# A change to a kernel

A Trainium2 kernel in Tile. Each change is traced through the code before it is run; then its result is given, and at the end why.

## The inputs

From the reference program:

~~~python
D_MODEL = 2048
BATCH = 1
SEQ = 512
DEPTH = 2
GRID_W = 64
CTX_LEN = 256
EPS = 1e-6
ROPE_BASE = 10000.0
CHUNK = 64
Q_BLOCK = 128
RET_HEADS = 4
RET_HD = 128
D_RET = RET_HEADS * RET_HD
GDN_HEADS = 4
GDN_HD = 128
D_GDN = GDN_HEADS * GDN_HD
GDN_CONV = 5
MLA_HEADS = 8
MLA_NOPE = 128
MLA_ROPE = 64
MLA_VD = 128
MLA_Q_RANK = 768
MLA_KV_RANK = 512
D_MLA = MLA_HEADS * MLA_VD
MLA_SCALE = (MLA_NOPE + MLA_ROPE) ** -0.5
D_MIX = D_RET + D_GDN + D_MLA
IN_SPLITS = (D_RET, D_RET, D_RET, D_RET,
             D_GDN, D_GDN, D_GDN, D_GDN, 2 * GDN_HEADS, 2 * GDN_HEADS,
             MLA_Q_RANK, MLA_KV_RANK, MLA_ROPE, D_MLA)
D_IN = sum(IN_SPLITS)
kernel_name = 'hybrid_ret_gdn_mla_prefix_dit'
_drawn_inputs = setup_inputs
def setup_inputs(seed: int = 0) -> dict:
    key = jax.random.key(seed)
    ks = jax.random.split(key, 20)
    f32 = jnp.float32
    def normal(k, shape, scale):
        return jax.random.normal(k, shape, f32) * scale
    def gain(k, shape):
        return 1.0 + 0.02 * jax.random.normal(k, shape, f32)
    base_decay = jnp.log(1.0 - 2.0 ** (-5.0 - jnp.arange(RET_HEADS, dtype=f32)))
    ret_log_decay = base_decay * jnp.exp(0.1 * jax.random.normal(ks[8], (DEPTH, 2, RET_HEADS), f32))
    dt = jnp.exp(jax.random.uniform(ks[10], (DEPTH, 2, GDN_HEADS), f32, math.log(1e-3), math.log(1e-1)))
    gdn_dt_bias = dt + jnp.log(-jnp.expm1(-dt))
    gdn_a_log = jnp.log(jax.random.uniform(ks[11], (DEPTH, 2, GDN_HEADS), f32, 1.0, 16.0))
    return {
        'x': normal(ks[0], (BATCH, SEQ, D_MODEL), 1.0),
        'c': normal(ks[1], (BATCH, D_MODEL), 1.0),
        'ctx': normal(ks[2], (BATCH, CTX_LEN, D_MODEL), 1.0),
        'c_ctx': normal(ks[3], (D_MODEL,), 1.0),
        'ada_w': normal(ks[4], (DEPTH, D_MODEL, 3 * D_MODEL), 0.5 * D_MODEL ** -0.5),
        'ada_b': normal(ks[5], (DEPTH, 3 * D_MODEL), 0.02),
        'norm_w': gain(ks[6], (DEPTH, D_MODEL)),
        'w_in': normal(ks[7], (DEPTH, D_MODEL, D_IN), D_MODEL ** -0.5),
        'ret_log_decay': ret_log_decay,
        'ret_norm_w': gain(ks[9], (DEPTH, RET_HD)),
        'gdn_conv_w': normal(ks[12], (DEPTH, GDN_CONV, 3 * D_GDN), GDN_CONV ** -0.5),
        'gdn_a_log': gdn_a_log,
        'gdn_dt_bias': gdn_dt_bias,
        'gdn_norm_w': gain(ks[13], (DEPTH, GDN_HD)),
        'mla_q_norm_w': gain(ks[14], (DEPTH, MLA_Q_RANK)),
        'mla_w_qb': normal(ks[15], (DEPTH, MLA_Q_RANK, MLA_HEADS * (MLA_NOPE + MLA_ROPE)), MLA_Q_RANK ** -0.5),
        'mla_kv_norm_w': gain(ks[16], (DEPTH, MLA_KV_RANK)),
        'mla_w_kvb': normal(ks[17], (DEPTH, MLA_KV_RANK, MLA_HEADS * (MLA_NOPE + MLA_VD)), MLA_KV_RANK ** -0.5),
        'w_out': normal(ks[18], (DEPTH, D_MIX, D_MODEL), D_MIX ** -0.5),
        'final_norm_w': gain(ks[19], (D_MODEL,)),
    }
def setup_inputs(seed=0):
    import zlib
    import numpy as np
    out = dict(_drawn_inputs(seed))
    spreads = {}
    factors = {'ada_b': 2.975,
     'norm_w': 8.0,
     'ret_norm_w': 8.0,
     'gdn_norm_w': 8.0,
     'mla_q_norm_w': 8.0,
     'mla_w_qb': 4.093,
     'mla_kv_norm_w': 8.0,
     'final_norm_w': 2.916}
    for name, (base, spread) in spreads.items():
        noise = np.random.default_rng([zlib.crc32(name.encode()), seed]).standard_normal(out[name].shape)
        drawn = base * np.exp(spread * noise) if base else spread * noise
        out[name] = __import__('jax').numpy.asarray(drawn.astype(out[name].dtype))
    for name, factor in factors.items():
        out[name] = (out[name] * factor).astype(out[name].dtype)
    return out
~~~

## The kernel

This version passes the check below. Parts that the changes do not touch are left out, as marked.

~~~python
import math
from contextlib import ExitStack
import numpy as np
import concourse.bass as bass
import concourse.tile as tile
from concourse import mybir
from concourse._compat import with_exitstack
F32 = mybir.dt.float32
F32R = mybir.dt.float32r
F16 = mybir.dt.float16
AF = mybir.ActivationFunctionType
ALU = mybir.AluOpType
# ... lines 13 to 15 left out
P = 128
DM = 2048
NL = 512
NX = 256
NT = NL + NX
DEPTH = 2
KD = DM // P
EPS = 1e-6
GRID_W = 64
ROPE_BASE = 10000.0
HD = 128
C_RET = 0
C_GDN = 2048
C_AB = 4096
C_CQ = 4112
C_CKV = 4880
C_KR = 5392
C_MG = 5456
NCH = 6
NLEV = 7
LOW = 20000
def _rope_tables(dim):
    rows = NL // GRID_W
    row = np.repeat(np.arange(rows), GRID_W).astype(np.float32)
    col = np.tile(np.arange(GRID_W), rows).astype(np.float32)
    q = dim // 4
# ... lines 42 to 78 stand in the diff
    blocks.append(sel)
    cst = np.concatenate(blocks, axis=1).astype(np.float32)
# ... lines 81 to 88 left out
    rope = np.concatenate([cos_r, sin_r], axis=1).astype(np.float32)
    ropem = np.concatenate([np.tile(cos_m, (2, 1)), np.tile(sin_m, (2, 1))], axis=1).astype(np.float32)
# ... lines 91 to 101 left out
):
    nc = tc.nc
    V, S, G, T = nc.vector, nc.scalar, nc.gpsimd, nc.tensor
    dma = nc.sync.dma_start
# ... lines 106 to 111 stand in the diff
        return ps.tile([P, 512], F32, name=name, tag="z", bufs=3)
    def pm(name="m"):
        return ps.tile([P, 1024], F32, name=name, tag="m", bufs=2)
    def pc(name="ch"):
# ... lines 116 to 130 stand in the diff
    V.memset(one1, 1.0)
    ident16 = const.tile([P, P], F16, name="ident16")
    V.tensor_copy(ident16, ident)
# ... lines 134 to 176 stand in the diff
        raw = wp.tile([P, 8, P], F32, name="raw", tag="raw", bufs=2)
        for ap, c0, ncol in segs:
            dma(out=raw[:, :n, c0:c0 + ncol],
                in_=ap[k0 * P:(k0 + n) * P].rearrange("(k p) c -> p k c", p=P))
        out_ = []
        for q0 in range(0, n, 4):
            q = min(4, n - q0)
            wh = wp.tile([P, 4, P], F32R, name="wh", tag="wh", bufs=3)
            wl = wp.tile([P, 4, P], F32R, name="wl", tag="wl", bufs=3)
            split(wh[:, :q, :m], wl[:, :q, :m], raw[:, q0:q0 + q, :m])
            out_ += [(wh[:, j, :m], wl[:, j, :m]) for j in range(q)]
        return out_
    def pmm(ws, xs, k0, nk, m, zl, zc):
        for j, (wh, wl) in enumerate(ws):
            k = k0 + j
            xh, xl = xs[k]
            for w, xx, first, last in ((wh, xh, True, False), (wh, xl, False, False), (wl, xh, False, True)):
                st, sp = first and k == 0, last and k == nk - 1
                T.matmul(zl[:m], lhsT=w, rhs=xx[:, NX:], start=st, stop=sp)
                if zc is not None:
                    T.matmul(zc[:m, :NX], lhsT=w, rhs=xx[:, :NX], start=st, stop=sp)
    def proj(segs, xs, m, need_ctx, ticks=False):
        nk = len(xs)
        zl = pz("zl")
        zc = pz("zc") if need_ctx else None
        for k0 in range(0, nk, 8):
            n = min(8, nk - k0)
            pmm(load_w(segs, k0, n, m), xs, k0, nk, m, zl, zc)
# ... lines 205 to 220 stand in the diff
            S.activation(out=dst[:m, 0:NX], in_=zc[:m, :NX], func=AF.Copy, scale=scale)
    def rsqrt(v, y, t):
        S.activation(out=y, in_=v, func=AF.Ln)
        S.activation(out=y, in_=y, func=AF.Exp, scale=-0.5)
        S.activation(out=t, in_=y, func=AF.Square)
        V.tensor_tensor(out=t, in0=t, in1=v, op=ALU.mult)
        V.tensor_scalar(out=t, in0=t, scalar1=-0.5, scalar2=1.5, op0=ALU.mult, op1=ALU.add)
        V.tensor_tensor(out=v, in0=y, in1=t, op=ALU.mult)
    def colsum(sq, lo):
        m = pm("ss")
        T.matmul(m[:, :NL], lhsT=ones, rhs=sq[:, NX:NT], start=True, stop=True)
# ... lines 232 to 238 stand in the diff
            V.tensor_scalar(out=v[:, :NX], in0=m[:, NL:NT], scalar1=inv, scalar2=EPS, op0=ALU.mult, op1=ALU.add)
        rsqrt(v[:, lo:NT], y[:, lo:NT], t[:, lo:NT])
        return v
    def sigmoid(e, src):
        S.activation(out=e, in_=src, func=AF.Abs)
        S.activation(out=e, in_=e, func=AF.Exp, scale=-1.0)
        S.activation(out=e, in_=e, func=AF.Ln, bias=one1[:e.shape[0]])
        V.scalar_tensor_tensor(out=e, in0=src, scalar=0.0, in1=e, op0=ALU.min, op1=ALU.subtract)
        S.activation(out=e, in_=e, func=AF.Exp)
    def silu_mul(dst, src, e):
        sigmoid(e, src)
        V.tensor_tensor(out=dst, in0=src, in1=e, op=ALU.mult)
    gate_d = [[dr.tile([P, NT], F32, name=f"gate_d{l}_{j}") for j in range(16)] for l in range(DEPTH)]
    mix_d = [[dr.tile([P, NT], F32, name=f"mix_d{l}_{j}") for j in range(16)] for l in range(DEPTH)]
    x_d = [[dr.tile([P, NT], F32, name=f"x_d{l}_{j}") for j in range(KD)] for l in range(DEPTH)]
    cq_d = [[dr.tile([P, NT], F32, name=f"cq_d{l}_{j}") for j in range(10)] for l in range(DEPTH)]
    rs_d = [[dr.tile([P, NT], F32, name=f"rs_d{l}_{j}") for j in range(2)] for l in range(DEPTH)]
    kr_d = [dr.tile([64, NT], F32, name=f"kr_d{l}") for l in range(DEPTH)]
    cs32 = const.tile([P, KD, 32], F32, name="cs32")
# ... lines 258 to 268 stand in the diff
            T.matmul(q[:, 2 * j:2 * j + 2], lhsT=e[:, j * P:(j + 1) * P], rhs=sel, start=True, stop=True)
        V.tensor_tensor(out=ada_t[l][:, n0:n0 + n, :],
                        in0=q[:, :2 * n].rearrange("p (a b) -> p a b", b=2),
                        in1=par[l, 0][:, n0:n0 + n].unsqueeze(2).to_broadcast([P, n, 2]), op=ALU.add)
        if 16 <= n0 < 32:
            k0 = n0 - 16
            V.tensor_scalar(out=s1[l][:, k0:k0 + n, :], in0=ada_t[l][:, n0:n0 + n, :],
                            scalar1=1.0, scalar2=None, op0=ALU.add)
            V.tensor_tensor(out=s1[l][:, k0:k0 + n, :], in0=s1[l][:, k0:k0 + n, :],
                            in1=par[l, 0][:, 48 + k0:48 + k0 + n].unsqueeze(2).to_broadcast([P, n, 2]), op=ALU.mult)
# ... lines 279 to 292 stand in the diff
        dma(out=raw, in_=ada_w[l, qd * 512:(qd + 1) * 512, s * 256:(s + 1) * 256].rearrange("(k p) c -> p k c", p=P))
        z = pz("ada")
        for g in range(4):
# ... lines 296 to 326 stand in the diff
        hh, hl = lslot(f"hh{k}"), lslot(f"hl{k}")
# ... lines 328 to 385 stand in the diff
                zl, zc = proj_in(l, (c0), hs, lo_ctx)
                z, e = ev("gz"), ev("ge")
# ... lines 388 to 391 left out
            accs = {}
            def latent(c0, j, need_ctx):
                kind = 0 if j < 6 else 1
                zl, zc = proj_in(l, (c0), hs, need_ctx)
                e = ev("ce")
# ... lines 397 to 415 stand in the diff
                dma(out=g[:, lo:NT], in_=gate_d[l][j][:, lo:])
                V.tensor_tensor(out=o[:, lo:], in0=o[:, lo:], in1=g[:, lo:NT], op=ALU.mult)
                dma(out=mix_d[l][j][:, lo:], in_=o[:, lo:])
            def kr_ab():
                zl, zc = proj_in(l, C_KR, hs, True)
# ... lines 421 to 466 left out
            def conv_in(dst, c0, grp, need_ctx):
# ... lines 468 to 482 left out
                e = mk("ce")
                silu_mul(dst[:, lo:NT], y[:, lo:NT], e[:, lo:NT])
# ... lines 485 to 491 stand in the diff
                g, be, gcol, egl, ekd, nbe = gs
                qT = pt("qT")
                qlo = NX if last else 0
# ... lines 495 to 513 left out
                for d in range(2):
# ... lines 515 to 534 left out
                    m = pm("qkp")
                    for n in qch:
# ... lines 537 to 543 stand in the diff
                        T.matmul(m[:, sl], lhsT=kT[:, sl], rhs=kT[:, sl], start=True, stop=True)
                    for n in range(NCH):
# ... lines 546 to 585 left out
                    for _ in range(2):
                        m = pm("rp")
# ... lines 588 to 594 stand in the diff
                            sl = slice(n * P, (n + 1) * P)
                            T.matmul(m[:, sl], lhsT=X[:, sl], rhs=R[:, sl], start=True, stop=True)
# ... lines 597 to 601 left out
                    for n in order:
                        sl = slice(n * P, (n + 1) * P)
                        p_ = pc("chain")
                        if St is None:
# ... lines 606 to 626 stand in the diff
                                V.scalar_tensor_tensor(out=S2, in0=St, scalar=egl[:, n, cl:cl + 1],
                                                       in1=p_[:, 2 * P:3 * P], op0=ALU.mult, op1=ALU.add)
# ... lines 629 to 639 left out
            def ret_head(h):
                qlo = NX if last else 0
                pq = []
                for which in range(2):
                    need = which == 1 or not last
                    lo = 0 if need else NX
# ... lines 646 to 657 stand in the diff
                    split(hi[:, lo:], lo_[:, lo:], z[:, lo:])
                    pq.append((hi, lo_))
                (qh, ql), (kh, kl) = pq
                zl, zc = proj_in(l, (C_RET + 1024 + h * P), hs, True)
# ... lines 662 to 664 left out
                for n in range(NCH):
                    T.transpose(m[:, n * P:(n + 1) * P], z[:, n * P:(n + 1) * P], ident)
                vh, vl = pt("vh", F32R), pt("vl", F32R)
# ... lines 668 to 674 stand in the diff
                    V.tensor_scalar(out=tb[:, o:o + 448], in0=dl[:, :448], scalar1=0.0, scalar2=la, op0=ALU.max, op1=ALU.mult)
# ... lines 676 to 718 left out
            fill = [lambda j=j: gate(C_RET + 1536 + j * P, j) for j in range(4)]
# ... lines 720 to 749 stand in the diff
            for j in range(10):
                kind = 0 if j < 6 else 1
# ... lines 752 to 756 left out
                hi, lo_ = lslot("ch"), lslot("cl")
                split(hi[:, lo:], lo_[:, lo:], t[:, lo:])
# ... lines 759 to 775 stand in the diff
            ropes = {}
            def up(h):
                if h % 2 == 0:
                    segs = [(wq[:, (h + e) * 192 + 128:(h + e) * 192 + 192], 64 * e, 64) for e in range(2)]
                    zl, zc = proj(segs, cq, P, not last)
# ... lines 781 to 788 stand in the diff
                for seg, xs, need in ((wq[:, h * 192:h * 192 + P], cq, not last), (wkv[:, h * 256:h * 256 + P], ckv, True),
                                      (wkv[:, h * 256 + P:h * 256 + 2 * P], ckv, True)):
                    zl, zc = proj([(seg, 0, P)], xs, P, need)
# ... lines 792 to 815 left out
            def softmax(src, dst):
                mx, sm_, rc = sm("mx", [P, 1]), sm("sm_", [P, 1]), sm("rc", [P, 1])
                V.tensor_reduce(out=mx, in_=src, op=ALU.max, axis=AX.X)
                V.tensor_scalar(out=mx, in0=mx, scalar1=-SC, scalar2=None, op0=ALU.mult)
                S.activation(out=dst, in_=src, func=AF.Exp, bias=mx, scale=SC, accum_out=sm_)
                V.reciprocal(rc, sm_)
# ... lines 822 to 835 stand in the diff
                for j in range(NCH):
                    so = 512 + j * P if j < 2 else (j - 2) * P
# ... lines 838 to 845 stand in the diff
                        T.matmul(acc, lhsT=a[:, sl], rhs=b, start=j == 0 and n == 0, stop=j == NCH - 1 and n == 2)
                V.tensor_tensor(out=res[:, NX:], in0=acc, in1=g[:, NX:], op=ALU.mult)
                if not last:
# ... lines 849 to 855 stand in the diff
                    for j in range(2):
# ... lines 857 to 864 stand in the diff
                        sl = slice(j * P, (j + 1) * P)
                        js = slice(256 * j, 256 * j + 256)
# ... lines 867 to 925 stand in the diff
_OUTS = [((1, 512, 2048), 'float32')]
def kernel(**inputs):
# ... lines 928 to 935 left out
    for name, a in feed.items():
        arrays[f"in_{name}_dram"] = a
        args.append(nc.dram_tensor(f"in_{name}_dram", a.shape, _mybir.dt.from_np(a.dtype), kind="ExternalInput").ap())
    for i, (shape, dtype) in enumerate(_OUTS):
        dt = _mybir.dt.from_np(np.dtype(dtype))
        args.append(nc.dram_tensor(f"out_{i}_dram", shape, dt, kind="ExternalOutput").ap())
# ... lines 942 to 946 left out
~~~

## The check

Each version is built for the chip and then run in the instruction-level simulator with its race detector on. The run must end, and the outputs must be finite and agree with the reference within bounds. A version can fail by a data race, a semaphore race, a deadlock, NaN or inf, wrong values, a read of memory that it has not written, or a refusal by the build. The simulator fills memory that was never written with NaN and refuses most reads of bytes that still belong to an earlier tile. Tile gives a tile its slot at its first write; tiles of one tag take their slots in the order in which the code first writes them, while other ready work may be reordered; a deadlock over slots is found when the kernel is built.

## Change 1, to the kernel above

~~~diff
--- before.py
+++ after.py
@@ -42,37 +42,27 @@
     inv = (np.float32(ROPE_BASE) ** (-np.arange(q, dtype=np.float32) / np.float32(q))).astype(np.float32)
     cos = np.zeros((dim, NL), np.float32)
     sin = np.zeros((dim, NL), np.float32)
-    perm = np.zeros((dim, dim), np.float32)
     for half, pos in enumerate((row, col)):
         ang = inv[:, None] * pos[None, :]
         for part in range(2):
             o = half * 2 * q + part * q
             cos[o:o + q] = np.cos(ang)
-            sin[o:o + q] = np.sin(ang)
-        o = half * 2 * q
-        for j in range(q):
-            perm[o + q + j, o + j] = -1.0
-            perm[o + j, o + q + j] = 1.0
-    return cos, sin, perm
+            sin[o:o + q] = np.sin(ang) * (1.0 if part else -1.0)
+    return cos, sin
 def _consts():
     i = np.arange(P)
     r, c = i[:, None], i[None, :]
     big = np.float32(1e30)
     blocks = [np.eye(P)]
-    cos_r, sin_r, perm_r = _rope_tables(HD)
-    cos_m, sin_m, perm_m = _rope_tables(64)
-    blocks.append(perm_r)
-    pm = np.zeros((P, P))
-    pm[:64, :64] = perm_m
-    pm[64:, 64:] = perm_m
-    blocks.append(pm)
+    cos_r, sin_r = _rope_tables(HD)
+    cos_m, sin_m = _rope_tables(64)
     blocks.append((r <= c) * 1.0)
     blocks.append((r >= c) * 1.0)
     blocks.append(np.where(c >= r, 0.0, -big))
     blocks.append(np.where(c <= r, 0.0, -big))
     blocks.append(np.where(c < r, 0.0, big))
     blocks.append(np.where(c > r, 0.0, big))
-    sel = np.zeros((P, P))
+    sel = np.zeros((P, 2))
     for g in range(4):
         for j in range(2):
             sel[32 * g + j, j] = 1.0
@@ -106,6 +96,7 @@
     const = ctx.enter_context(tc.tile_pool(name="const", bufs=1))
     lp = ctx.enter_context(tc.tile_pool(name="lp", bufs=32))
     wp = ctx.enter_context(tc.tile_pool(name="wp", bufs=2))
+    wk = ctx.enter_context(tc.tile_pool(name="wk", bufs=1))
     ps = ctx.enter_context(tc.tile_pool(name="ps", bufs=1, space=PSUM))
     dr = ctx.enter_context(tc.tile_pool(name="dr", bufs=1, space=DRAM))
     def pz(name="z"):
@@ -116,15 +107,28 @@
         return ps.tile([P, 512], F32, name=name, tag="ch", bufs=1)
     def lslot(name):
         return lp.tile([P, NT], F32R, name=name, tag="L")
+    BUFS = {"t": 4, "ev": 3, "p": 6, "d": 4, "xr": 1, "lacc": 1}
+    def w_(tag, name, dt=F32):
+        return wk.tile([P, NT], dt, name=name, tag=tag, bufs=BUFS[tag])
+    mk = lambda name: w_("t", name)
+    ev = lambda name: w_("ev", name)
+    def abuf(name, n):
+        return wk.tile([P, 1024], F32, name=name, tag="a", bufs=1)[:, :n]
+    def hbuf(name, n, dt):
+        t = wk.tile([P, 2048 // mybir.dt.size(dt)], dt, name=name, tag="h", bufs=5)
+        return t[:, :n]
+    XTAGS = ["ev"] * 3 + ["a", "xr", "lacc"] + ["d"] * 4 + ["p"] * 6
+    def xtile(k):
+        return abuf(f"xt{k}", NT) if XTAGS[k] == "a" else w_(XTAGS[k], f"xt{k}")
     S.preload_act_table_set("natural_log_exp_and_others")
-    cst = const.tile([P, 10 * P], F32, name="cst")
+    cst = const.tile([P, 7 * P + 2], F32, name="cst")
     dma(out=cst, in_=k_cst)
     blk = lambda j: cst[:, j * P:(j + 1) * P]
-    ident, rot_r, rot_m = blk(0), blk(1), blk(2)
-    gmask = (blk(3), blk(4))
-    neg_t = (blk(5), blk(6))
-    pos_s = (blk(7), blk(8))
-    sel = cst[:, 9 * P:9 * P + 2]
+    ident = blk(0)
+    gmask = (blk(1), blk(2))
+    neg_t = (blk(3), blk(4))
+    pos_s = (blk(5), blk(6))
+    sel = cst[:, 7 * P:7 * P + 2]
     ones = const.tile([P, P], F32, name="ones")
     V.memset(ones, 1.0)
     one1 = const.tile([P, 1], F32, name="one1")
@@ -134,43 +138,37 @@
     lev16 = const.tile([P, 2, NLEV, P], F16, name="lev16")
     def bc_rows(name, src, n):
         t = const.tile([P, n], F32, name=name)
-        dma(out=t, in_=src.partition_broadcast(P))
+        G.dma_start(out=t, in_=src.partition_broadcast(P))
         return t
     ld_b = bc_rows("ld_b", ret_log_decay.rearrange("l d h -> (l d h)"), 16)
     al_b = bc_rows("al_b", gdn_a_log.rearrange("l d h -> (l d h)"), 16)
     dt_b = bc_rows("dt_b", gdn_dt_bias.rearrange("l d h -> (l d h)"), 16)
     ngx = const.tile([P, 16], F32, name="ngx")
-    S.activation(out=ngx, in_=al_b, func=AF.Exp)
-    V.tensor_scalar(out=ngx, in0=ngx, scalar1=-1.0, scalar2=None, op0=ALU.mult)
     par = {}
-    def load_params(pool):
-        rows = lambda ap: ap.rearrange("(n p) -> n p", p=P)
-        for l in range(DEPTH):
-            for half in range(2):
-                st = pool.tile([P, P], F32, name="pst", tag="pst", bufs=1)
-                V.memset(st, 0.0)
-                if half == 0:
-                    dma(out=st[0:48], in_=rows(ada_b[l]))
-                    dma(out=st[48:64], in_=rows(norm_w[l]))
-                    dma(out=st[64:80], in_=rows(final_norm_w))
-                    dma(out=st[80:96], in_=rows(c[0]))
-                    dma(out=st[96:112], in_=rows(c_ctx))
-                else:
-                    for j in range(5):
-                        dma(out=st[12 * j:12 * j + 12], in_=rows(gdn_conv_w[l, j]))
-                    dma(out=st[60:66], in_=rows(mla_q_norm_w[l]))
-                    dma(out=st[66:70], in_=rows(mla_kv_norm_w[l]))
-                    dma(out=st[70:71], in_=rows(ret_norm_w[l]))
-                    dma(out=st[71:72], in_=rows(gdn_norm_w[l]))
-                p_ = pc("pst_ps")
-                T.transpose(p_[:, :P], st, ident)
-                d = const.tile([P, P], F32, name=f"par{l}{half}")
-                V.tensor_copy(d, p_[:, :P])
-                par[l, half] = d
+    rows = lambda ap: ap.rearrange("(n p) -> n p", p=P)
+    def col_params(parts, n, name):
+        st = mk("pst")
+        V.memset(st[:, :P], 0.0)
+        o = 0
+        for ap in parts:
+            r = ap.shape[0] // P
+            G.dma_start(out=st[o:o + r, :P], in_=rows(ap))
+            o += r
+        p_ = pz("pst_ps")
+        T.transpose(p_[:, :P], st[:, :P], ident)
+        d = const.tile([P, n], F32, name=name)
+        V.tensor_copy(d, p_[:, :n])
+        return d
+    def load_params(l):
+        par[l, 0] = col_params([ada_b[l], norm_w[l], final_norm_w], 80, f"par{l}0")
+        par[l, 1] = col_params([gdn_conv_w[l, j] for j in range(5)] +
+                               [mla_q_norm_w[l], mla_kv_norm_w[l], ret_norm_w[l], gdn_norm_w[l]], 72, f"par{l}1")
     def split(hi, lo, src):
         S.copy(hi, src)
         V.tensor_tensor(out=lo, in0=src, in1=hi.bitcast(F32), op=ALU.subtract)
-    def load_w(segs, k0, n, m):
+    def load_w(segs, k0, n, m, first=True):
+        if not first:
+            return load_w_(segs, k0, n, m)
         with tc.high_priority():
             return load_w_(segs, k0, n, m)
     def load_w_(segs, k0, n, m):
@@ -205,16 +203,29 @@
             if ticks:
                 tick()
         return zl, zc
-    first_segs = [[(w_in[0][:, C_KR:C_KR + 64], 0, 64), (w_in[0][:, C_AB:C_AB + 16], 64, 16)],
-                  [(w_in[0][:, C_GDN:C_GDN + P], 0, P)], [(w_in[0][:, C_GDN + 512:C_GDN + 512 + P], 0, P)]]
+    FIRST = (C_KR, C_GDN, C_GDN + 512)
     ready = {}
+    def in_segs(l, c0):
+        if c0 == C_KR:
+            return [(w_in[l][:, C_KR:C_KR + 64], 0, 64), (w_in[l][:, C_AB:C_AB + 16], 64, 16)], 80
+        return [(w_in[l][:, c0:c0 + P], 0, P)], P
+    def first_groups(l, produce):
+        hs = []
+        za, zb = pm("f1"), pm("f2")
+        zs = [(pz("zl"), pz("zc")), (za[:, :512], za[:, 512:] if l < DEPTH - 1 else None), (zb[:, :512], zb[:, 512:])]
+        for qd in range(4):
+            hs += produce(qd)
+            for c0, (zl, zc) in zip(FIRST, zs):
+                segs, m = in_segs(l, c0)
+                pmm(load_w(segs, 4 * qd, 4, m, False), hs, 4 * qd, KD, m, zl, zc)
+        for c0, z in zip(FIRST, zs):
+            ready[l, c0] = z
+        return hs
     def proj_in(l, c0, hs, need_ctx):
-        if l == 0 and c0 in ready:
-            return ready.pop(c0)
-        if c0 == C_KR:
-            segs = [(w_in[l][:, C_KR:C_KR + 64], 0, 64), (w_in[l][:, C_AB:C_AB + 16], 64, 16)]
-            return proj(segs, hs, 80, need_ctx, True)
-        return proj([(w_in[l][:, c0:c0 + P], 0, P)], hs, P, need_ctx, True)
+        if (l, c0) in ready:
+            return ready.pop((l, c0))
+        segs, m = in_segs(l, c0)
+        return proj(segs, hs, m, need_ctx, True)
     def evac(dst, zl, zc, m=P, scale=1.0):
         S.activation(out=dst[:m, NX:NT], in_=zl[:m], func=AF.Copy, scale=scale)
         if zc is not None:
@@ -232,7 +243,7 @@
         if lo == 0:
             T.matmul(m[:, NL:NT], lhsT=ones, rhs=sq[:, :NX], start=True, stop=True)
         return m
-    def rstd_from(m, mk, lo, inv):
+    def rstd_from(m, lo, inv):
         v, y, t = mk("rv"), mk("ry"), mk("rt")
         V.tensor_scalar(out=v[:, NX:NT], in0=m[:, :NL], scalar1=inv, scalar2=EPS, op0=ALU.mult, op1=ALU.add)
         if lo == 0:
@@ -258,11 +269,11 @@
     ada_t = [const.tile([P, 48, 2], F32, name=f"ada_t{l}") for l in range(DEPTH)]
     s1 = [const.tile([P, KD, 2], F32, name=f"s1_{l}") for l in range(DEPTH)]
     def prep_c():
-        sil = const.tile([P, 32], F32, name="sil")
-        silu_mul(sil, par[0, 0][:, 80:112], const.tile([P, 32], F32, name="sile"))
+        cc = col_params([c[0], c_ctx], 32, "cc")
+        silu_mul(cc, cc, mk("sile")[:, :32])
         V.memset(cs32, 0.0)
         for j in range(2):
-            V.tensor_copy(cs32[:, :, j], sil[:, 16 * j:16 * j + 16])
+            V.tensor_copy(cs32[:, :, j], cc[:, 16 * j:16 * j + 16])
     def ada_finish(l, n0, n, e, alloc):
         q = alloc("ada_q")
         for j in range(n):
@@ -279,14 +290,14 @@
     def ada_early(l, s):
         z = pc("ada")
         for k in range(KD):
-            raw = lp.tile([P, 512], F32, name="araw", tag="L")
+            raw = hbuf("araw", 512, F32)
             dma(out=raw, in_=ada_w[l, k * P:(k + 1) * P, s * 512:(s + 1) * 512])
             g = k % 4
             T.matmul(z[32 * g:32 * g + 32], lhsT=cs32[:, k, :], rhs=raw,
                      start=k < 4, stop=k >= 12, tile_position=(0, 32 * g))
-        e = lp.tile([P, 512], F32, name="ada_e", tag="L")
-        S.copy(e, z)
-        ada_finish(l, 4 * s, 4, e, pc)
+        e = mk("ada_e")
+        S.copy(e[:, :512], z)
+        ada_finish(l, 4 * s, 4, e, pz)
     ada_state = {}
     def ada_quad(l, s, qd):
         raw = wp.tile([P, 4, 256], F32, name="araw", tag="raw", bufs=2)
@@ -296,31 +307,31 @@
             T.matmul(z[32 * g:32 * g + 32, :256], lhsT=cs32[:, 4 * qd + g, :], rhs=raw[:, g, :],
                      start=True, stop=True, tile_position=(0, 32 * g))
         if qd == 0:
-            ada_state[0] = wp.tile([P, 256], F32, name="ada_e", tag="ada_e", bufs=1)
+            ada_state[0] = wp.tile([P, 256], F32, name="ada_e", tag="ada_e", bufs=2)
             S.copy(ada_state[0], z[:, :256])
         else:
             e = ada_state[0]
             V.tensor_tensor(out=e, in0=e, in1=z[:, :256], op=ALU.add)
         if qd == 3:
-            ada_finish(l, 2 * s, 2, ada_state[0], pz)
+            ada_state[1] = (l, 2 * s, 2, ada_state[0], pz)
     ada_jobs = iter([(0, s, q) for s in range(16, 24) for q in range(4)] +
                     [(1, s, q) for s in range(24) for q in range(4)])
     def tick():
+        if 1 in ada_state:
+            ada_finish(*ada_state.pop(1))
         j = next(ada_jobs, None)
         if j:
             ada_quad(*j)
-    def xtags(pool):
-        return lambda name: pool.tile([P, NT], F32, name=name, tag="xt", bufs=4)
-    def sq_acc(acc, first, src, lo, mk):
+    def sq_acc(acc, first, src, lo):
         if first:
             S.activation(out=acc[:, lo:NT], in_=src, func=AF.Square)
         else:
             t = mk("sq")
             S.activation(out=t[:, lo:NT], in_=src, func=AF.Square)
             V.tensor_tensor(out=acc[:, lo:NT], in0=acc[:, lo:NT], in1=t[:, lo:NT], op=ALU.add)
-    def make_h(l, k, xt, rstd, mk):
+    def make_h(l, k, xk, rstd):
         t = mk("hx")
-        V.tensor_tensor(out=t, in0=xt[:, k, :], in1=rstd, op=ALU.mult)
+        V.tensor_tensor(out=t, in0=xk, in1=rstd, op=ALU.mult)
         for a, b, j in ((NX, NT, 0), (0, NX, 1)):
             S.activation(out=t[:, a:b], in_=t[:, a:b], func=AF.Identity,
                          scale=s1[l][:, k, j:j + 1], bias=ada_t[l][:, k, j:j + 1])
@@ -328,58 +339,51 @@
         split(hh, hl, t)
         return hh, hl
     def start():
-        with tc.tile_pool(name="xp0", bufs=1) as xp:
-            mk = xtags(xp)
-            load_params(xp)
-            prep_c()
-            for o in range(0, 2 * NLEV * P, 768):
-                w = min(768, 2 * NLEV * P - o)
-                lv = mk("lv")
-                dma(out=lv[:, :w], in_=k_lev[:, o:o + w])
-                V.tensor_copy(lev16.rearrange("p a b c -> p (a b c)")[:, o:o + w], lv[:, :w])
-            xt = xp.tile([P, KD, NT], F32, name="xt_all")
-            acc = xp.tile([P, NT], F32, name="acc")
-            for qd in range(4):
-                for i in range(NCH):
-                    src = ctxt[0, i * P:(i + 1) * P] if i < 2 else x[0, (i - 2) * P:(i - 1) * P]
-                    n = mk("xn")
-                    dma(out=n[:, :512], in_=src[:, qd * 512:(qd + 1) * 512])
-                    m = pm("xtp")
-                    for j in range(4):
-                        T.transpose(m[:, j * P:(j + 1) * P], n[:, j * P:(j + 1) * P], ident)
-                    V.tensor_copy(xt[:, 4 * qd:4 * qd + 4, i * P:(i + 1) * P],
-                                  m[:, :512].rearrange("p (a b) -> p a b", b=P))
-            for k in range(KD):
-                sq_acc(acc, k == 0, xt[:, k, :], 0, mk)
-            rstd = rstd_from(colsum(acc, 0), mk, 0, 1.0 / DM)
-            hs = []
-            za, zb = pm("f1"), pm("f2")
-            zs = [(pz("zl"), pz("zc")), (za[:, :512], za[:, 512:]), (zb[:, :512], zb[:, 512:])]
-            for qd in range(4):
-                ada_early(0, qd)
-                ada_early(0, 4 + qd)
-                for k in range(4 * qd, 4 * qd + 4):
-                    hs.append(make_h(0, k, xt, rstd, mk))
-                for gi, (zl, zc) in enumerate(zs):
-                    m = 80 if gi == 0 else P
-                    pmm(load_w(first_segs[gi], 4 * qd, 4, m), hs, 4 * qd, KD, m, zl, zc)
-            for c0, z in zip((C_KR, C_GDN, C_GDN + 512), zs):
-                ready[c0] = z
-            for k in range(KD):
-                dma(out=x_d[0][k], in_=xt[:, k, :])
+        prep_c()
+        load_params(0)
+        xn = []
+        for qd in range(4):
+            for i in range(NCH):
+                src = ctxt[0, i * P:(i + 1) * P] if i < 2 else x[0, (i - 2) * P:(i - 1) * P]
+                n = lp.tile([P, 512], F32, name="xn", tag="L")
+                dma(out=n, in_=src[:, qd * 512:(qd + 1) * 512])
+                xn.append(n)
+        xt = []
+        acc = mk("acc")
+        for k in range(KD):
+            m = pm("xtp")
+            for i in range(NCH):
+                T.transpose(m[:, i * P:(i + 1) * P], xn[6 * (k // 4) + i][:, (k % 4) * P:(k % 4 + 1) * P], ident)
+            t = xtile(k)
+            V.tensor_copy(t, m[:, :NT])
+            xt.append(t)
+            sq_acc(acc, k == 0, t, 0)
+        rstd = rstd_from(colsum(acc, 0), 0, 1.0 / DM)
+        def produce(qd):
+            ada_early(0, qd)
+            ada_early(0, 4 + qd)
+            return [make_h(0, k, xt[k], rstd) for k in range(4 * qd, 4 * qd + 4)]
+        hs = first_groups(0, produce)
+        for k in range(KD):
+            dma(out=x_d[0][k], in_=xt[k])
+        for o in range(0, 2 * NLEV * P, 768):
+            w = min(768, 2 * NLEV * P - o)
+            lv = mk("lv")
+            dma(out=lv[:, :w], in_=k_lev[:, o:o + w])
+            V.tensor_copy(lev16.rearrange("p a b c -> p (a b c)")[:, o:o + w], lv[:, :w])
+        S.activation(out=ngx, in_=al_b, func=AF.Exp)
+        V.tensor_scalar(out=ngx, in0=ngx, scalar1=-1.0, scalar2=None, op0=ALU.mult)
+        load_params(1)
         return hs
     def phase_a(l, hs):
         last = l == DEPTH - 1
         parB = par[l, 1]
-        with tc.tile_pool(name=f"g{l}", bufs=1) as gp:
-            mk = lambda name: gp.tile([P, NT], F32, name=name, tag="t", bufs=4)
-            ev = lambda name: gp.tile([P, NT], F32, name=name, tag="ev", bufs=3)
-            pt = lambda name, dt=F32: gp.tile([P, NT], dt, name=name, tag="p", bufs=6)
-            dt_ = lambda name, dt=F32: gp.tile([P, NT], dt, name=name, tag="d", bufs=4)
-            at_ = lambda name: gp.tile([P, 896], F32, name=name, tag="a", bufs=1)
-            xr_ = lambda name, dt: gp.tile([P, NT], dt, name=name, tag="xr", bufs=1)
-            h16 = lambda name: gp.tile([P, NT], F16, name=name, tag="h", bufs=6)
-            sm = lambda name, shape: gp.tile(shape, F32, name=name)
+        if True:
+            pt = lambda name, dt=F32: w_("p", name, dt)
+            dt_ = lambda name, dt=F32: w_("d", name, dt)
+            xr_ = lambda name, dt: w_("xr", name, dt)
+            h16 = lambda name: hbuf(name, NT, F16)
+            sm = lambda name, shape: wk.tile(shape, F32, name=name, tag=name, bufs=1)
             c6 = lambda ap: ap[:, :NT].rearrange("p (n c) -> p n c", c=P)
             def gate(c0, j):
                 lo_ctx = not last
@@ -397,19 +401,19 @@
                 lo = 0 if need_ctx else NX
                 evac(e, zl, zc)
                 if kind not in accs:
-                    accs[kind] = gp.tile([P, NT], F32, name="lacc", tag="lacc", bufs=1)
-                    sq_acc(accs[kind], True, e[:, lo:], lo, mk)
+                    accs[kind] = w_("lacc", "lacc")
+                    sq_acc(accs[kind], True, e[:, lo:], lo)
                 else:
-                    sq_acc(accs[kind], False, e[:, lo:], lo, mk)
+                    sq_acc(accs[kind], False, e[:, lo:], lo)
                 dma(out=cq_d[l][j][:, lo:], in_=e[:, lo:])
                 if j == 5 or j == 9:
                     n = 768 if kind == 0 else 512
-                    r = rstd_from(colsum(accs[kind], lo), mk, lo, 1.0 / n)
+                    r = rstd_from(colsum(accs[kind], lo), lo, 1.0 / n)
                     dma(out=rs_d[l][kind][:, lo:], in_=r[:, lo:NT])
             def out_norm(o, lo, wcol, j):
                 sq = mk("osq")
                 S.activation(out=sq[:, lo:NT], in_=o[:, lo:], func=AF.Square)
-                r = rstd_from(colsum(sq, lo), mk, lo, 1.0 / HD)
+                r = rstd_from(colsum(sq, lo), lo, 1.0 / HD)
                 V.scalar_tensor_tensor(out=o[:, lo:], in0=o[:, lo:], scalar=wcol, in1=r[:, lo:NT],
                                        op0=ALU.mult, op1=ALU.mult)
                 g = mk("og")
@@ -485,7 +489,7 @@
             def l2(dst, lo, scale):
                 sq = mk("lsq")
                 S.activation(out=sq[:, lo:NT], in_=dst[:, lo:], func=AF.Square)
-                r = rstd_from(colsum(sq, lo), mk, lo, 1.0)
+                r = rstd_from(colsum(sq, lo), lo, 1.0)
                 V.scalar_tensor_tensor(out=dst[:, lo:], in0=dst[:, lo:], scalar=scale, in1=r[:, lo:NT],
                                        op0=ALU.mult, op1=ALU.mult)
             def gdn_head(h, gs):
@@ -537,7 +541,7 @@
                         sl = slice(n * P, (n + 1) * P)
                         T.matmul(m[:, sl], lhsT=kT[:, sl], rhs=qT[:, sl], start=True, stop=True)
                     V.tensor_tensor(out=att[:, qlo:], in0=m[:, qlo:NT], in1=et[:, qlo:NT], op=ALU.mult)
-                    A = at_("A")
+                    A = abuf("A", NT)
                     m = pm("kkp")
                     for n in range(NCH):
                         sl = slice(n * P, (n + 1) * P)
@@ -588,7 +592,7 @@
                         for n in range(NCH):
                             sl = slice(n * P, (n + 1) * P)
                             T.matmul(m[:, sl], lhsT=A[:, sl], rhs=Xt[:, sl], start=True, stop=True)
-                        R = gp.tile([P, NT], F32R, name="R", tag="t", bufs=4)
+                        R = w_("t", "R", F32R)
                         V.tensor_tensor(out=c6(R), in0=bc(ident), in1=c6(m), op=ALU.subtract)
                         m = pm("xrp")
                         for n in range(NCH):
@@ -606,21 +610,21 @@
                             r = vn[:, sl]
                         else:
                             T.matmul(p_[:, 0:P], lhsT=kT[:, sl], rhs=St, start=True, stop=True)
-                            r = gp.tile([P, P], F32, name="r", tag="sr", bufs=2)
+                            r = wk.tile([P, P], F32, name="r", tag="sr", bufs=1)
                             V.scalar_tensor_tensor(out=r, in0=p_[:, 0:P], scalar=nbe[:, n, cl:cl + 1],
                                                    in1=vn[:, sl], op0=ALU.mult, op1=ALU.add)
                         T.matmul(p_[:, P:2 * P], lhsT=Xt[:, sl], rhs=r, start=True, stop=True)
                         if n != order[-1]:
-                            vd = gp.tile([P, P], F32, name="vd", tag="svd", bufs=2)
+                            vd = wk.tile([P, P], F32, name="vd", tag="svd", bufs=1)
                             V.tensor_scalar(out=vd, in0=p_[:, P:2 * P], scalar1=ekd[:, n, cl:cl + 1], scalar2=None,
                                             op0=ALU.mult)
                             vnew = None
                         if n in qch:
-                            vnew = gp.tile([P, P], F32, name="vnew", tag="svn", bufs=2)
+                            vnew = wk.tile([P, P], F32, name="vnew", tag="svn", bufs=1)
                             S.copy(vnew, p_[:, P:2 * P])
                         if n != order[-1]:
                             T.matmul(p_[:, 2 * P:3 * P], lhsT=kn[:, sl], rhs=vd, start=True, stop=True)
-                            S2 = gp.tile([P, P], F32, name="St", tag="ss", bufs=2)
+                            S2 = wk.tile([P, P], F32, name="St", tag="ss", bufs=2)
                             if St is None:
                                 V.tensor_copy(S2, p_[:, 2 * P:3 * P])
                             else:
@@ -646,12 +650,12 @@
                     zl, zc = proj_in(l, (C_RET + 512 * which + h * P), hs, need)
                     z = ev("rz")
                     evac(z, zl, zc, scale=1.0 if which == 0 else HD ** -0.5)
-                    m = pm("rot")
-                    T.matmul(m[:, :NL], lhsT=rot_r, rhs=z[:, NX:], start=True, stop=True)
-                    t, ct = mk("rs"), mk("rc")
+                    r, t, ct = mk("rr"), mk("rs"), mk("rc")
+                    for b in range(4):
+                        dma(out=r[32 * b:32 * b + 32, :NL], in_=z[32 * (b ^ 1):32 * (b ^ 1) + 32, NX:])
                     dma(out=t[:, :NL], in_=k_rope[:, NL:])
                     dma(out=ct[:, :NL], in_=k_rope[:, :NL])
-                    V.tensor_tensor(out=t[:, :NL], in0=m[:, :NL], in1=t[:, :NL], op=ALU.mult)
+                    V.tensor_tensor(out=t[:, :NL], in0=r[:, :NL], in1=t[:, :NL], op=ALU.mult)
                     V.tensor_tensor(out=z[:, NX:], in0=z[:, NX:], in1=ct[:, :NL], op=ALU.mult)
                     V.tensor_tensor(out=z[:, NX:], in0=z[:, NX:], in1=t[:, :NL], op=ALU.add)
                     hi, lo_ = pt("rh", F32R), pt("rl", F32R)
@@ -668,7 +672,7 @@
                 split(vh, vl, m[:, :NT])
                 la = ld_b[:, 8 * l + h:8 * l + h + 1]
                 lb = ld_b[:, 8 * l + 4 + h:8 * l + 4 + h + 1]
-                tb, tb2 = at_("tb"), xr_("tb2", F32)
+                tb, tb2 = abuf("tb", 896), xr_("tb2", F32)
                 for o in (0, 448):
                     dl, t2 = mk("dl"), mk("t2")
                     dma(out=dl[:, :448], in_=k_delta[:, o:o + 448])
@@ -720,30 +724,25 @@
             fill += [lambda j=j: latent(C_CQ + j * P, j, not last) for j in range(6)]
             fill += [lambda j=j: latent(C_CKV + j * P, 6 + j, True) for j in range(4)]
             fill += [lambda j=j: gate(C_MG + j * P, 8 + j) for j in range(8)]
+            nf = [5, 5, 4, 4]
             for h in range(4):
                 gdn_head(h, gs)
-                for f in fill[4 * h:4 * h + 4]:
-                    f()
-            for f in fill[16:18]:
-                f()
-            for h in range(4):
+                for _ in range(nf[h]):
+                    fill.pop(0)()
                 ret_head(h)
-                for f in fill[18 + h:19 + h]:
-                    f()
     def phase_b(l):
         last = l == DEPTH - 1
         parB = par[l, 1]
         qlo = NX if last else 0
         SC = (128 + 64) ** -0.5
-        with tc.tile_pool(name=f"m{l}", bufs=1) as mp:
-            mk = lambda name: mp.tile([P, NT], F32, name=name, tag="t", bufs=4)
-            sm = lambda name, shape: mp.tile(shape, F32, name=name, tag=name, bufs=4)
-            rope = mp.tile([P, 2 * NL], F32, name="ropem")
+        if True:
+            sm = lambda name, shape: wk.tile(shape, F32, name=name, tag=name, bufs=4)
+            rope = abuf("ropem", 2 * NL)
             dma(out=rope, in_=k_ropem)
             rs = []
             for j in range(2):
                 lo = qlo if j == 0 else 0
-                t = mp.tile([P, NT], F32, name=f"rs{j}", tag="p_", bufs=8)
+                t = w_("p", f"rs{j}")
                 dma(out=t[:, lo:], in_=rs_d[l][j][:, lo:])
                 rs.append(t)
             cs = []
@@ -759,17 +758,17 @@
                 cs.append((hi, lo_))
             cq, ckv = cs[:6], cs[6:]
             def rope_apply(z):
-                m = pm("rotm")
-                T.matmul(m[:, :NL], lhsT=rot_m, rhs=z[:, NX:], start=True, stop=True)
-                t = mk("rt")
-                V.tensor_tensor(out=t[:, :NL], in0=m[:, :NL], in1=rope[:, NL:], op=ALU.mult)
+                r = mk("rt")
+                for b in range(8):
+                    dma(out=r[16 * b:16 * b + 16, :NL], in_=z[16 * (b ^ 1):16 * (b ^ 1) + 16, NX:])
+                V.tensor_tensor(out=r[:, :NL], in0=r[:, :NL], in1=rope[:, NL:], op=ALU.mult)
                 V.tensor_tensor(out=z[:, NX:], in0=z[:, NX:], in1=rope[:, :NL], op=ALU.mult)
-                V.tensor_tensor(out=z[:, NX:], in0=z[:, NX:], in1=t[:, :NL], op=ALU.add)
+                V.tensor_tensor(out=z[:, NX:], in0=z[:, NX:], in1=r[:, :NL], op=ALU.add)
             z = mk("krz")
             dma(out=z[0:64], in_=kr_d[l])
             dma(out=z[64:128], in_=kr_d[l])
             rope_apply(z)
-            krh, krl = mp.tile([P, NT], F32R, name="krh"), mp.tile([P, NT], F32R, name="krl")
+            krh, krl = w_("xr", "krh", F32R), w_("lacc", "krl", F32R)
             split(krh, krl, z)
             wq, wkv = mla_w_qb[l], mla_w_kvb[l]
             heads = {}
@@ -781,8 +780,8 @@
                     z = mk("qrz")
                     evac(z, zl, zc)
                     rope_apply(z)
-                    a = mp.tile([P, NT], F32R, name="qrh", tag="qrh", bufs=2)
-                    b = mp.tile([P, NT], F32R, name="qrl", tag="qrl", bufs=2)
+                    a = w_("d", "qrh", F32R)
+                    b = w_("d", "qrl", F32R)
                     split(a[:, qlo:], b[:, qlo:], z[:, qlo:])
                     ropes[h // 2] = (a, b)
                 r = []
@@ -822,14 +821,14 @@
                 V.tensor_scalar(out=dst, in0=dst, scalar1=rc, scalar2=None, op0=ALU.mult)
             def attend(h):
                 _, _, (vh, vl) = heads[h]
-                g = mk("g")
+                g = ev("g")
                 dma(out=g[:, qlo:], in_=gate_d[l][8 + h][:, qlo:])
-                res = mk("res")
+                res = ev("res")
                 pts = []
                 for i in range(4):
                     m = pm("sc")
                     scores(h, slice(NX + i * P, NX + (i + 1) * P), NT, m, 0)
-                    p_ = mp.tile([P, NT], F32, name="p_", tag="p_", bufs=8)
+                    p_ = w_("p", "p_")
                     softmax(m[:, :NT], p_)
                     pts.append(p_)
                 acc = pc("oacc")
@@ -838,8 +837,8 @@
                     z = pz("ptp")
                     for i in range(4):
                         T.transpose(z[:, i * P:(i + 1) * P], pts[i][:, so:so + P], ident)
-                    th = mp.tile([P, NL], F32R, name="th", tag="th", bufs=3)
-                    tl = mp.tile([P, NL], F32R, name="tl", tag="tl", bufs=3)
+                    th = hbuf("th", NL, F32R)
+                    tl = hbuf("tl", NL, F32R)
                     split(th, tl, z)
                     sl = slice(j * P, (j + 1) * P)
                     for n, (a, b) in enumerate(((vh, th), (vh, tl), (vl, th))):
@@ -849,7 +848,7 @@
                     m = pm("scc")
                     for i in range(2):
                         scores(h, slice(i * P, (i + 1) * P), 256, m, 512 * i)
-                    p_ = mp.tile([P, NT], F32, name="pc_", tag="p_", bufs=8)
+                    p_ = w_("p", "pc_")
                     for i in range(2):
                         softmax(m[:, 512 * i:512 * i + 256], p_[:, 256 * i:256 * i + 256])
                     z = pz("ptc")
@@ -857,8 +856,8 @@
                         for i in range(2):
                             T.transpose(z[:, 256 * j + i * P:256 * j + (i + 1) * P],
                                         p_[:, 256 * i + j * P:256 * i + (j + 1) * P], ident)
-                    th = mp.tile([P, NL], F32R, name="th", tag="th", bufs=3)
-                    tl = mp.tile([P, NL], F32R, name="tl", tag="tl", bufs=3)
+                    th = hbuf("th", NL, F32R)
+                    tl = hbuf("tl", NL, F32R)
                     split(th, tl, z)
                     acc = pc("oacc")
                     for j in range(2):
@@ -867,59 +866,77 @@
                         for n, (a, b) in enumerate(((vh, th), (vh, tl), (vl, th))):
                             T.matmul(acc[:, :NX], lhsT=a[:, sl], rhs=b[:, js], start=j == 0 and n == 0, stop=j == 1 and n == 2)
                     V.tensor_tensor(out=res[:, :NX], in0=acc[:, :NX], in1=g[:, :NX], op=ALU.mult)
-                dma(out=mix_d[l][8 + h][:, qlo:], in_=res[:, qlo:])
+                if h < 7:
+                    dma(out=mix_d[l][8 + h][:, qlo:], in_=res[:, qlo:])
+                return res
             up(0)
             for h in range(8):
-                attend(h)
+                res = attend(h)
                 if h < 7:
                     up(h + 1)
-    def phase_c(l):
+            return res
+    def phase_c(l, res):
         last = l == DEPTH - 1
         lo = NX if last else 0
-        with tc.tile_pool(name=f"x{l}", bufs=1) as xp:
-            mk = xtags(xp)
-            ms = []
-            for j in range(16):
+        ms = []
+        for j in range(16):
+            if j < 15:
                 t = mk("mx")
                 dma(out=t[:, lo:], in_=mix_d[l][j][:, lo:])
-                hi, lo_ = lslot("mh"), lslot("ml")
-                split(hi[:, lo:], lo_[:, lo:], t[:, lo:])
-                ms.append((hi, lo_))
-            xt = xp.tile([P, KD, NT], F32, name="xt_all")
-            acc = xp.tile([P, NT], F32, name="acc")
-            for k in range(KD):
-                xo = mk("xo")
-                dma(out=xo[:, lo:], in_=x_d[l][k][:, lo:])
-                zl, zc = proj([(w_out[l][:, k * P:(k + 1) * P], 0, P)], ms, P, not last)
-                V.scalar_tensor_tensor(out=xt[:, k, NX:], in0=zl, scalar=ada_t[l][:, 32 + k, 0:1], in1=xo[:, NX:],
-                                       op0=ALU.mult, op1=ALU.add)
-                if not last:
-                    V.scalar_tensor_tensor(out=xt[:, k, :NX], in0=zc[:, :NX], scalar=ada_t[l][:, 32 + k, 1:2],
-                                           in1=xo[:, :NX], op0=ALU.mult, op1=ALU.add)
-                    dma(out=x_d[l + 1][k], in_=xt[:, k, :])
-                sq_acc(acc, k == 0, xt[:, k, lo:], lo, mk)
-            rstd = rstd_from(colsum(acc, lo), mk, lo, 1.0 / DM)
+            else:
+                t = res
+            hi, lo_ = lslot("mh"), lslot("ml")
+            split(hi[:, lo:], lo_[:, lo:], t[:, lo:])
+            ms.append((hi, lo_))
+        acc = mk("acc")
+        xt = []
+        nat = {}
+        for k in range(KD):
+            xo = mk("xo")
+            dma(out=xo[:, lo:], in_=x_d[l][k][:, lo:])
+            zl, zc = proj([(w_out[l][:, k * P:(k + 1) * P], 0, P)], ms, P, not last)
+            xk = xo if last else xtile(k)
+            V.scalar_tensor_tensor(out=xk[:, NX:], in0=zl, scalar=ada_t[l][:, 32 + k, 0:1], in1=xo[:, NX:],
+                                   op0=ALU.mult, op1=ALU.add)
             if not last:
-                return [make_h(l + 1, k, xt, rstd, mk) for k in range(KD)]
-            for k in range(KD):
-                V.scalar_tensor_tensor(out=xt[:, k, NX:], in0=xt[:, k, NX:], scalar=par[0, 0][:, 64 + k:65 + k],
-                                       in1=rstd[:, NX:], op0=ALU.mult, op1=ALU.mult)
-            for i in range(4):
-                for qd in range(4):
-                    z = pz("fo")
-                    for j in range(4):
-                        T.transpose(z[:, j * P:(j + 1) * P], xt[:, 4 * qd + j, NX + i * P:NX + (i + 1) * P], ident)
-                    o = mk("fo")
-                    if qd % 2:
-                        S.copy(o[:, :512], z)
-                    else:
-                        V.tensor_copy(o[:, :512], z)
-                    dma(out=out[0, i * P:(i + 1) * P, qd * 512:(qd + 1) * 512], in_=o[:, :512])
+                V.scalar_tensor_tensor(out=xk[:, :NX], in0=zc[:, :NX], scalar=ada_t[l][:, 32 + k, 1:2],
+                                       in1=xo[:, :NX], op0=ALU.mult, op1=ALU.add)
+                dma(out=x_d[l + 1][k], in_=xk)
+                xt.append(xk)
+            sq_acc(acc, k == 0, xk[:, lo:], lo)
+            if last:
+                S.activation(out=xk[:, NX:], in_=xk[:, NX:], func=AF.Copy, scale=par[0, 0][:, 64 + k:65 + k])
+                z = pm("fo")
+                for i in range(4):
+                    T.transpose(z[:, i * P:(i + 1) * P], xk[:, NX + i * P:NX + (i + 1) * P], ident)
+                for i in range(4):
+                    if k % 6 == 0:
+                        nat[i, k // 6] = w_(("p", "p", "d")[k // 6] if i < 3 or k // 6 == 2 else ("ev", "ev")[k // 6],
+                                            f"nat{i}_{k // 6}")
+                    o = nat[i, k // 6][:, (k % 6) * P:(k % 6 + 1) * P]
+                    (V.tensor_copy if i % 2 else S.copy)(o, z[:, i * P:(i + 1) * P])
+        if not last:
+            rstd = rstd_from(colsum(acc, lo), lo, 1.0 / DM)
+            return first_groups(l + 1, lambda qd: [make_h(l + 1, k, xt[k], rstd) for k in range(4 * qd, 4 * qd + 4)])
+        m = pm("fs")
+        for i in range(4):
+            T.matmul(m[:, i:i + 1], lhsT=acc[:, NX + i * P:NX + (i + 1) * P], rhs=ones[:, 0:1], start=True, stop=True)
+        v, y, t = (wk.tile([P, 4], F32, name=n, tag=n, bufs=1) for n in ("fv", "fy", "ft"))
+        V.tensor_scalar(out=v, in0=m[:, :4], scalar1=1.0 / DM, scalar2=EPS, op0=ALU.mult, op1=ALU.add)
+        rsqrt(v, y, t)
+        for i in range(4):
+            for g in range(3):
+                n = min(6, KD - 6 * g) * P
+                o = nat[i, g][:, :n]
+                if (3 * i + g) % 2:
+                    S.activation(out=o, in_=o, func=AF.Copy, scale=v[:, i:i + 1])
+                else:
+                    V.tensor_scalar(out=o, in0=o, scalar1=v[:, i:i + 1], scalar2=None, op0=ALU.mult)
+                dma(out=out[0, i * P:(i + 1) * P, g * 768:g * 768 + n], in_=o)
     hs = start()
     for l in range(DEPTH):
         phase_a(l, hs)
-        phase_b(l)
-        hs = phase_c(l)
+        hs = phase_c(l, phase_b(l))
 _INS = ['x', 'c', 'ctx', 'c_ctx', 'ada_w', 'ada_b', 'norm_w', 'w_in', 'ret_log_decay', 'ret_norm_w',
         'gdn_conv_w', 'gdn_a_log', 'gdn_dt_bias', 'gdn_norm_w', 'mla_q_norm_w', 'mla_w_qb',
         'mla_kv_norm_w', 'mla_w_kvb', 'w_out', 'final_norm_w']
~~~

### Trace

1. Hunks in order.
 - Rope tables: permutation matrices dropped, the sign folded into `sin`. `cst` shrinks to 7*P+2 columns.
 - New pool `wk` with tags t 4, ev 3, p 6, d 4, xr 1, lacc 1, a 1, h 5. It replaces pools xp0, g, m and x.
 - Parameters: `col_params`, `load_params(l)`, `bc_rows` on the gpsimd queue. `load_w` gains a flag.
 - `first_groups` and `ready[l, c0]` now serve both layers.
 - `ada_finish` moves from the quad with qd == 3 to the next `tick()`. `ada_e` gets 2 bufs.
 - `start()` is rewritten around `xtile`.
 - phase_a: `h` 6 to 5, sr/svd/svn 2 to 1, rope by partition-shifting DMAs, and the fill loop is rewritten with `nf`.
 - phase_b: tags p, d, xr, lacc, h. Head 7's result is returned in SBUF.
 - phase_c: `res` is used directly, the final scale is applied after the transpose, `nat` tiles are added.

2. Constants. Blocks are eye, two masks, two neg, two pos: seven blocks, then `sel` of 2 columns. Width is 898 and `sel = cst[:, 7 * P:7 * P + 2]` gives 896:898. The old matrix had -1 at perm[o+q+j, o+j]. As lhsT this gives output row o+j = -z[o+q+j] and row o+q+j = +z[o+j]. The new sign is -1 for part 0 and +1 for part 1. For HD, q=32 and `32 * (b ^ 1)` swaps 0/1 and 2/3. For 64, q=16 and eight blocks swap likewise. The values agree.

3. Parameters. Rows are 48+16+16=80, matching n=80 and the reads at 48+k0 and 64+k. The second set is 60+6+4+1+1=72, with ret at 70 and gdn at 71. The pair c, c_ctx gives 32 columns, and `16 * j` selects them. `V.memset(st[:, :P], 0.0)` covers the unfilled rows before the transpose.

4. Does `start()` run out of slots? `xn` takes 24 of 32 L slots. The transposes read them before `rstd`, and `hh`/`hl` need it, so releases do not wait on those. XTAGS has 3+1+1+1+4+6=16 entries, each matching its tag's bufs. In `first_groups`, f1 and f2 hold both m slots and zl, zc hold two z slots. `ada_q` cycles through the third z slot, and `produce` needs no `pm`. No cycle appears here.

5. `hbuf`: 2048 bytes in either dtype, so 768 fp16 or 512 fp32 fit. How many `h16` tiles live together in gdn_head cannot be told, since those lines are left out. In phase_b `th`, `tl` need two of five. Tag p holds `rs` (2), then four `p_` plus one `pc_`, within six. Tag d holds two qrh/qrl pairs, which is four.

6. The fill list. It is `gate(C_RET...)` 4, latent 6, latent 4, `gate(C_MG + j * P, 8 + j)` 8, so 22 entries. The old loops ran fill[0:16], fill[16:18] and fill[18:22]: all 22, each once. The new code has `nf = [5, 5, 4, 4]` and `for _ in range(nf[h]): fill.pop(0)()`.
 - h=0 pops entries 0-4: ret gates 0-3 and latent 0.
 - h=1 pops 5-9: latent 1-5.
 - h=2 pops 10-13: the four latents 6-9.
 - h=3 pops 14-17: `C_MG` gates j=0..3, that is gate_d indices 8-11.

 The sum is 18. Entries 18-21, gates j=4..7, stay in the list. Does a later line drain it? After `ret_head(h)` the function ends and `def phase_b(l)` follows. The old slicing relied on a list that the heads did not consume, and no printed line inside a head touches it.

7. Who then reads those tiles? In `attend(h)`: `dma(out=g[:, qlo:], in_=gate_d[l][8 + h][:, qlo:])`. For h=0..3 the indices 8-11 are written. For h=4 it reads gate_d[0][12], whose only visible writer would be `gate(C_MG + 4 * P, 12)`, which is never called. Head 7 reads gate_d[0][15] the same way. `gate_d` tiles are separate DRAM tiles, one per l and j, so no other gate covers these bytes. The load therefore reads memory with no writer, on every schedule, and its result goes into `V.tensor_tensor(out=res[:, NX:], in0=acc, in1=g[:, NX:], op=ALU.mult)`.

8. Ada jobs. `tick()` runs once per 8-k group, so twice per in-projection. The column layout has 51 groups: ret 16, gdn 16, kr 1, cq 6, ckv 4, mla gate 8. Three are in `ready`, leaving 48 and 96 ticks if all ran. Layer 0 gate columns need 32 jobs. Layer 1 shift and scale (s=0..15) need 64. That sums to exactly 96. With four gates missing there are 88 ticks, so s=14 and s=15 of layer 1 are not computed before phase_c(0). The deferred finish adds one more lag: even at 96 ticks the s=15 result would wait in `ada_state[1]`, because the projections of phase_b and phase_c pass no ticks. `make_h(1, k, ...)` reads `s1[l][:, k, j:j + 1]` for k=12..15. Those columns come from n0=28 and 30, finished only in phase_a(1). This is a second unwritten read, in program order after step 7. It assumes the unprinted gdn_head makes its 16 projections, as the layout implies.

9. Remaining places. `first_groups(1, ...)` gives None for the q context, consistent with the last layer needing only latent columns there. In phase_c(1), `nat` for i<3 uses p, p, d: 6 p and 3 d. For i=3 it uses ev, ev, d: 2 ev and the fourth d. `res` occupies ev only until its split. Widths are 768, 768 and 512, summing to 2048. The `fs` matmul puts token sums on partitions, which fits per-partition scales after the transpose, and the row scale commutes with the gain.

10. sr, svd and svn with one buffer each. `r` is consumed by its matmul before the next chunk writes it, and `vd` likewise before the next. This is serialisation without a cycle in the printed lines.

11. Weighing. The gate tiles 12-15 without a writer are certain on every schedule and are met in phase_b(0), before the missing scales of step 8. Whether this is reported as the unwritten read itself or as NaN after the multiply depends on the checker. The read of never-written DRAM comes first in the data flow, so that is the forecast, with NaN next.

Verdict before the run: it reads memory that it has not written, or goes out of bounds (chance of passing: 3 in 100).

### Result

The version produced NaN or inf.

~~~text
NonfiniteError: gate_d0_12_101 has 98304 nan elements, 100%
~~~

## Trying a fix

Steps 6 and 7 found this: gate_d0_12_101 is layer 0, index 12, and its 98304 elements are 128 times 768, the whole tile. One more fill call after each ret_head(h) restores 22. Step 8's deferred s=15 finish also needs a flush before phase_c(0).

~~~diff
--- before.py
+++ after.py
@@ -731,4 +731,7 @@
                     fill.pop(0)()
                 ret_head(h)
+                fill.pop(0)()
+            if 1 in ada_state:
+                ada_finish(*ada_state.pop(1))
     def phase_b(l):
         last = l == DEPTH - 1
~~~

The heads now call 18 + 4 = 22 entries, so gate tiles 12 to 15 of both layers get writers, and layer 0 regains 96 ticks for its 96 jobs. The flush writes the last two columns of s1[1] before make_h reads them. The added calls use rotating z and ev tiles that are released inside each call. The remaining risk is a tick count that differs in the left-out gdn_head, or a numerical fault hidden in the rewritten final phase. Chance of passing: 83 in 100.

The patched version passed the check.

The pass confirms that four more `fill.pop(0)()` calls and the flush suffice together; no run tested the flush alone, and the patched version was not run on a chip. The patch cures the missing writes and keeps the interleaved heads, giving up only the deferral of the finish pending at the end of `phase_a`. The 96 ticks rest on the left-out `gdn_head`. The flush could also stand before `first_groups` in `phase_c`.

## Why change 1 failed

The deciding rule, that every tile read needs a writer, comes from the code and the check's stated NaN fill. The old loops took `fill[4 * h:4 * h + 4]`, `fill[16:18]` and `fill[18 + h:19 + h]`, which protected the read in `attend`; an immediate `ada_finish` at `qd == 3` protected the modulation. A chip would be harmed too (not run): heads 4 to 7 would be multiplied by whatever DRAM held.

The trace in hindsight. Step 11 put the unwritten read first and NaN "next"; the check reported NaN.

Steps 6 and 7 decided the case.

Step 8 is false in its range "k=12..15. Those columns come from n0=28 and 30". At 88 ticks, 56 layer 1 jobs run, so s = 13 ends on the last tick and its finish is still pending. The unfinished columns are n0 = 26, 28 and 30, k = 10..15.

Step 8's tick count rests on gdn_head's left-out projections, and step 5 left the `h16` count open; the patched version shows that five slots build. Given that count, step 8's second fault is absent from the patched version: the restored calls complete the jobs, and the flush runs the s = 15 finish before `phase_c(0)`.

To carry over. When sliced loops over a job list become counted pops, sum the counts against the list's length and find the writer of each tile read later. When a job's finish is deferred to the next call, check that such a call comes before the first reader.
